# A change to a kernel

A Trainium2 kernel in raw Bass. Each change is traced through the code before it is run; then its result is given, and at the end why.

## The inputs

From the reference program:

~~~python
D_MODEL = 1024
BATCH = 1
SEQ = 256
DEPTH = 1
DEC_BATCH = 1
DEC_SEQ = 64
PAST_LEN = 512
CHUNK = 64
EPS = 1e-6
D_S5 = 512
S5_GROUP = 16
S5_GROUPS = D_S5 // S5_GROUP
S5_STATE = 64
ML_HEADS = 4
ML_HEAD_DIM = 128
D_ML = ML_HEADS * ML_HEAD_DIM
N_EXPERTS = 32
TOP_K = 4
D_FF = 1024
SWIGLU_LIMIT = 7.0
SWIGLU_ALPHA = 1.702
MOE_BLOCK = 128
D_IN = D_S5 + 4 * D_ML + 2 * ML_HEADS + 2 * D_MODEL
kernel_name = 'hybrid_s5_mlstm_moe_stream_step'
~~~

The reference program's inputs, by name, type and shape:

~~~text
x_prompt: float32 [1, 256, 1024]
x_sample: float32 [1, 64, 1024]
state_s5_re: float32 [1, 1, 32, 64]
state_s5_im: float32 [1, 1, 32, 64]
state_ml_C: float32 [1, 1, 4, 128, 128]
state_ml_n: float32 [1, 1, 4, 128]
state_ml_m: float32 [1, 1, 4]
norm_mix: float32 [1, 1024]
w_in: float32 [1, 1024, 4616]
b_ig: float32 [1, 4]
b_fg: float32 [1, 4]
s5_a_re: float32 [1, 32, 64]
s5_a_im: float32 [1, 32, 64]
s5_log_dt: float32 [1, 32]
s5_b_re: float32 [1, 32, 64, 16]
s5_b_im: float32 [1, 32, 64, 16]
s5_c_re: float32 [1, 32, 16, 64]
s5_c_im: float32 [1, 32, 16, 64]
s5_d: float32 [1, 512]
w_s5_glu: float32 [1, 512, 2048]
ml_gn: float32 [1, 512]
w_ml_out: float32 [1, 512, 1024]
w_out: float32 [1, 1024, 1024]
norm_moe: float32 [1, 1024]
w_router: float32 [1, 1024, 32]
b_router: float32 [1, 32]
w_gate_up: float32 [1, 32, 1024, 2048]
b_gate_up: float32 [1, 32, 2048]
w_down: float32 [1, 32, 1024, 1024]
b_down: float32 [1, 32, 1024]
norm_final: float32 [1024]
~~~

## The kernel

This version passes the check below. Parts that the changes do not touch are left out, as marked.

~~~python
from contextlib import ExitStack
import numpy as np
import concourse.bass as bass
from concourse import mybir
P = 128
ALU = mybir.AluOpType
ACT = mybir.ActivationFunctionType
AX_X = mybir.AxisListType.X
F32 = mybir.dt.float32
BF16 = mybir.dt.bfloat16
I32 = mybir.dt.int32
U32 = mybir.dt.uint32
D = 1024
DK = D // P
TP, TS = 256, 64
T = TP + TS
TILES = [(0, 128), (128, 128), (256, 64)]
# ... lines 18 to 21 left out
NJ = S5G * S5P // P
H, HD = 4, 128
NE, TOPK, FF = 32, 4, 1024
FK = FF // P
SLOT = 64
MAXB = -(-T // SLOT)
# ... lines 28 to 38 left out
C_ID, C_TRI, C_ONE, C_SLOT, C_EXP = 0, 128, 256, 384, 512
C_KEEP = 544
# ... lines 41 to 44 left out
CHUNK = 2048
WIDE = 2 * CHUNK
# ... lines 47 to 74 left out
def hybrid_stream_step(nc, a, out):
    with ExitStack() as ctx:
# ... lines 77 to 79 left out
        def S(name):
            if name not in sems:
                sems[name] = ctx.enter_context(nc.semaphore(name))
            return sems[name]
        class Order:
            def __init__(self, eng, name):
                self.eng, self.sem, self.count = eng, S(name), 0
            def start(self, ins):
                self.count += 1
                ins.then_inc(self.sem, 1)
            def wait(self):
                self.eng.wait_ge(self.sem, self.count)
            def __call__(self, ins):
                self.start(ins)
                self.wait()
        FIRST = CHUNKS * WIDE
        big = sb("big", [P, FIRST + 3 * DK * T + 4 * T])
        ring, after = big[:, 0:FIRST], big[:, FIRST:]
        m2 = sb("m2", [P, 12288])
        acc = sb("acc", [P, 3, D])
        uT = sb("uT", [P, 4, T])
        bgu3 = sb("bgu3", [P, 2 * FF], BF16)
        cst = sb("cst", [P, C_KEEP])
        vc = sb("vc", [P, 16])
        st = sb("st", [P, 24])
# ... lines 105 to 107 left out
        cum = sb("cum", [1, NE + 1], I32)
        cumf = sb("cumf", [1, 4, NE + 1])
        psum = ctx.enter_context(nc.psum_tensor("psum", [P, 8, 512], F32))
        PJ = [psum[:, 0], psum[:, 1], psum[:, 4], psum[:, 5]]
        GB, UB, DB, HB, XB, PTB, CB = 0, 1, 2, 3, 4, 5, 6
        XT = (2, 6, 4)
        LB, RB = (5, 2, 7), (3, 6, 2)
        LAST = (CB, GB, DB)
        ident = cst[:, C_ID:C_ID + P]
        ones = cst[:, C_ONE:C_ONE + P]
        def flat(t):
            n = len(t.shape)
            if n == 2:
                return t[:, :]
            names = " ".join("abcde"[:n - 1])
            return t.rearrange(f"p {names} -> p ({names})")
        def cut(ap, *dims):
            names = "abcde"[:len(dims)]
            return ap.rearrange(f"p ({' '.join(names)}) -> p {' '.join(names)}", **dict(zip(names, dims)))
# ... lines 127 to 151 left out
        wg = r.take(DK, 32)
# ... lines 153 to 155 left out
        bnat, bpad = w.take(2, NJ, S5C), w.take(2, NJ, 32)
# ... lines 157 to 194 left out
        osb = w.take(512)
# ... lines 196 to 198 left out
        pt = w.take(T)
# ... lines 200 to 205 left out
        square2 = cut(m2[:, 0:3 * D], 3, D)
        bd3 = cut(w.take(D // 2).bitcast(BF16), 1, D)[0:3 * NE, 0]
        nfb = nmb
# ... lines 209 to 247 left out
        for g in range(4):
            groups.append([(4, 0, w_glu[:, :, 256 * g:256 * g + 256]),
                           (4, 256, w_glu[:, :, D + 256 * g:D + 256 * g + 256])])
# ... lines 251 to 310 left out
                row = 4 * (c - GU_CHUNKS) * P
                src = a["w_down"][0, bass.ds(e, 1), row:row + 4 * P, :].rearrange("a (p k) n -> p (a k n)", k=4)
            eng.dma_start(dst, src).then_inc(S(f"w_landed{k}"), 16)
        @block.sync
# ... lines 315 to 325 stand in the diff
                    dst = cut(wr[:, g % 3], kk, CHUNK // kk)[:, :, c0:c0 + src.shape[2]]
                    sp.dma_start(dst, src).then_inc(S(f"slot_landed{g % 3}"), 16)
                if g == 0:
                    for n, x in ((A_RE, a["s5_a_re"][0]), (A_IM, a["s5_a_im"][0]), (H0R, a["state_s5_re"][0, 0]), (H0I, a["state_s5_im"][0, 0])):
# ... lines 330 to 336 stand in the diff
                    for k, x in enumerate((a["s5_c_re"][0], a["s5_c_im"][0])):
                        sp.dma_start(cnat[:, k], x.rearrange("g c s -> (g c) s").rearrange("(q r) s -> r q s", r=P)).then_inc(S("cnat_landed"), 16)
                    sp.dma_start(c0n, a["state_ml_C"][0, 0].rearrange("h v k -> v h k")).then_inc(S("c0_landed"), 16)
                    sp.dma_start(n0n, a["state_ml_n"][0, 0]).then_inc(S("c0_landed"), 16)
                    sp.dma_start(wg[:, :, 0:H], w_in[:, :, GATE0:GATE0 + H]).then_inc(S("wg_landed"), 16)
                    sp.dma_start(wg[:, :, H:2 * H], w_in[:, :, GATE0 + H:GATE0 + 2 * H]).then_inc(S("wg_landed"), 16)
# ... lines 343 to 346 left out
                    sp.dma_start(flat(prm[0:4, NRM + 1:NRM + 3, :]), a["norm_moe"][0].rearrange("(c q) -> c q", q=2 * P)).then_inc(S("nm_landed"), 16)
# ... lines 348 to 356 left out
                if g == 23:
                    sp.wait_ge(S("hT_read"), NC)
                    sp.wait_ge(S("cn_ready"), NC)
# ... lines 360 to 366 stand in the diff
                if g == 23:
                    sp.wait_ge(S("pj_done"), T_ML)
                    sp.dma_start(wrt, a["w_router"][0].rearrange("(k p) e -> p k e", p=P)).then_inc(S("wrt_landed"), 16)
# ... lines 370 to 383 left out
            def load_expert(turn_, r, peeled=False):
                e = turn_ * TURN + r
                if r != 1 or not peeled:
                    before = sp.value_load(cum[0:1, bass.ds(e - 1, 1)], min_val=0, max_val=NE * MAXB)
# ... lines 388 to 390 left out
                before = sp.value_load(cum[0:1, bass.ds(e, 1)], min_val=1, max_val=NE * MAXB)
# ... lines 392 to 399 left out
            for i, (t0, n) in enumerate(TILES):
                sp.wait_ge(S("y_ready"), i + 1)
                sp.dma_start(y_rows[i], acc[0:n, i, :]).then_inc(S("y_stored"), 16)
            sp.wait_ge(S("y_stored"), 48)
        @block.tensor
        def _(pe):
            def turn(dst, src, n):
                return pe.transpose(dst, src, ident[0:n, 0:n])
            def head(h, n):
                c = C_HEAD - C_KEEP + h * P
# ... lines 410 to 414 left out
            def project(j, g, kk, rhs, col):
# ... lines 416 to 418 left out
                w = cut(wr[:, g % 3], kk, CHUNK // kk)
# ... lines 420 to 422 left out
            def project_v(j, chunks):
# ... lines 424 to 426 left out
                for n, c in enumerate(chunks):
                    for k in range(DK):
                        for hp in range(2):
                            w = cut(wr[:, (6 + hp) % 3], DK, CHUNK // DK)
                            mm = pe.matmul(bank(j)[half(hp), n * 2 * HD:(n + 1) * 2 * HD], xnT[:, k, c * CH:(c + 1) * CH], w[:, k, :],
                                           start=(k == 0), stop=(k == DK - 1), skip_group_check=True)
# ... lines 433 to 522 left out
            def natural(n):
# ... lines 524 to 528 left out
                for i, c in enumerate(range(2 * n, min(2 * n + 2, NC))):
                    for a_ in range(2):
                        for hp in range(2):
                            mm = pe.matmul(psum[half(hp), 6 + n % 2, (2 * i + a_) * HD:(2 * i + a_ + 1) * HD],
                                           kT[:, 2 * hp + a_, c * CH:(c + 1) * CH], ident, start=True, stop=True, skip_group_check=True)
                mm.then_inc(S("nat_done"), 1)
            def scores(a_):
                if a_ == 0:
                    pe.wait_ge(S("nat_read"), 3)
                for c in range(NC):
                    for hp in range(2):
                        mm = pe.matmul(psum[half(hp), 6 + a_, c * CH:(c + 1) * CH], kT[:, 2 * hp + a_, c * CH:(c + 1) * CH],
                                       qT[:, 2 * hp + a_, c * CH:(c + 1) * CH], start=True, stop=True, skip_group_check=True)
# ... lines 542 to 544 left out
            def chunk(c):
                if c > 0:
# ... lines 547 to 550 left out
                    for a_ in range(2):
                        for hp in range(2):
                            h = 2 * hp + a_
                            mm = pe.matmul(psum[half(hp), 4, cols(a_)], qT[:, h, c * CH:(c + 1) * CH], state[:, h, :],
                                           start=True, stop=True, skip_group_check=True)
# ... lines 556 to 561 left out
                for a_ in range(2):
                    for hp in range(2):
                        mm = pe.matmul(psum[:, 6 + hp, cols(a_)], kn[half(hp), c, a_, :], vw[half(hp), a_, :],
                                       start=True, stop=True, skip_group_check=True)
# ... lines 566 to 571 left out
                for a_ in range(2):
                    for hp in range(2):
                        mm = pe.matmul(psum[half(hp), 2 + hp, cols(a_)], wt[half(hp), a_, c, :], vn[half(hp), c, a_, :],
                                       start=True, stop=True, skip_group_check=True)
# ... lines 576 to 593 left out
                for n in range(4):
                    mm = turn(psum[0:NJ, 2, n * P:(n + 1) * P], fin[:, n, :], P)
                mm.then_inc(S("finT"), 1)
            steps = dict(s5_columns=s5_columns, gate_part=gate_part, gate_sum=gate_sum, state_in=state_in,
# ... lines 598 to 604 stand in the diff
                    mm = turn(psum[:, 2 + 2 * i + k // 4, (k % 4) * P:(k % 4) * P + n], xn[0:n, i, k * P:(k + 1) * P], n)
                mm.then_inc(S("xT"), 1)
# ... lines 607 to 612 stand in the diff
                if 12 <= j < 16:
                    project_v(j, ((0, 1), (2,), (3,), (4,))[j - 12])
                else:
                    project(j, j // 2, DK, xnT, (j % 2) * P)
# ... lines 617 to 645 left out
            wo = [wo0] + [cut(wr[:, g % 3], DK, 256) for g in range(G_OUT, G_OUT + 3)]
            def rows_out(i, gg):
                t0, n = TILES[i]
# ... lines 649 to 656 left out
                for k in range(DK):
                    for at in range(0, P, n):
                        c = at // n * w
                        mm = pe.matmul(PJ[j % 2][at:at + n, 0:w], gS[:, k, t0:t0 + n], wo[gg][:, k, c:c + w],
                                       start=(k == 0), stop=(k == DK - 1), skip_group_check=True)
                mm.then_inc(S("pj_done"), 1)
            def x1_turned(i, ks, b, rows_):
                n = TILES[i][1]
                pe.wait_ge(S("x1_ready"), rows_)
                for k in ks:
                    at = (k - ks[0]) * n
                    mm = turn(psum[:, b + at // 512, at % 512:at % 512 + n], acc[0:n, i, k * P:(k + 1) * P], n)
                mm.then_inc(S("xmT"), 1)
            def logits(i, ks):
                n = TILES[i][1]
                for k in ks:
                    mm = pe.matmul(psum[0:n, LB[i], 0:NE], xT[i][:, k, :], wrt[:, k, :],
                                   start=(k == 0), stop=(k == DK - 1), skip_group_check=True)
                return mm
            def rank(i, b):
                n, nb = TILES[i][1], TILES[b][1]
# ... lines 678 to 724 left out
            def combine(g, i):
                t0, n = TILES[i]
# ... lines 727 to 729 left out
                pe.wait_ge(S("added"), 6 * g + (2 * i + 2))
                pe.sem_inc(S("combine_go"), 1)
                for hf in range(2):
                    s64 = slice(SLOT * hf, SLOT * hf + SLOT)
                    mm = pe.matmul(psum[0:n, CB + hf, :], pt[s64, t0:t0 + n], osb[s64, :], start=True, stop=True)
                mm.then_inc(S("combined"), 1)
# ... lines 736 to 742 left out
            def expert(turn_, r):
                e = turn_ * TURN + r
                first = pe.value_load(cum[0:1, bass.ds(e, 1)], min_val=0, max_val=NE * MAXB)
                end = pe.value_load(cum[0:1, bass.ds(e + 1, 1)], min_val=1, max_val=NE * MAXB)
                with pe.Fori(first, end) as g:
                    pe.wait_ge(S("gu_read"), 2 * g + 2)
                    pe.wait_ge(S("xe_ready"), g + 1)
                    for c in range(GU_CHUNKS):
                        pe.wait_ge(S(f"w_landed{slot(r, c)}"), 16 * loads(turn_, r, c))
                        for k in range(2):
                            for gu in range(2):
                                for hf in range(2):
                                    base = slot(r, c) * WIDE + k * CHUNK + gu * FF + hf * 512
                                    mm = pe.matmul(psum[SLOT * hf:SLOT * hf + SLOT, GB + gu, :], xeT[:, GU_CHUNKS * k + c, :], big[:, base:base + 512],
                                                   start=(c + k == 0), stop=(c == GU_CHUNKS - 1 and k == 1), skip_group_check=True)
                                if c == GU_CHUNKS - 1 and k == 1 and gu == 0:
                                    mm.then_inc(S("gate_done"), 1)
                            if c == GU_CHUNKS - 1 and k == 0:
                                pe.wait_ge(S("csel_ready"), g + 1)
                                for gu in range(2):
                                    for hf in range(2):
                                        base = gu * FF + hf * 512
                                        pe.matmul(psum[SLOT * hf:SLOT * hf + SLOT, GB + gu, :], csel, bgu3[0:3 * NE, base:base + 512],
                                                  start=False, stop=False, skip_group_check=True)
# ... lines 767 to 770 left out
                    for i, (t0, n) in enumerate(TILES):
                        mm = turn(psum[:, PTB, t0:t0 + n], pw[0:n, i, :], n)
# ... lines 773 to 780 left out
                    for hf in range(2):
                        mm = pe.matmul(psum[SLOT * hf:SLOT * hf + SLOT, DB, :], csel, bd3[:, hf * 512:(hf + 1) * 512],
                                       start=True, stop=False, skip_group_check=True)
                    mm.then_inc(S("csel_used"), 1)
                    for c in range(DN_CHUNKS):
                        k_down = slot(r, GU_CHUNKS + c)
                        pe.wait_ge(S(f"w_landed{k_down}"), 16 * loads(turn_, r, GU_CHUNKS + c))
                        for m in range(4):
# ... lines 789 to 792 left out
                            for hf in range(2):
                                base = k_down * WIDE + m * D + hf * 512
                                mm = pe.matmul(psum[SLOT * hf:SLOT * hf + SLOT, DB, :], hT[:, m, c, :], big[:, base:base + 512],
                                               start=False, stop=(c == DN_CHUNKS - 1 and m == 3), skip_group_check=True)
# ... lines 797 to 799 left out
                    expert(turn_, r)
            blocks = pe.value_load(cum[0:1, NE:NE + 1], min_val=1, max_val=NE * MAXB)
            pe.wait_ge(S("osb_ready"), blocks + 1)
            pe.wait_ge(S("pt_ready"), blocks + 1)
# ... lines 804 to 813 stand in the diff
            def deviation(i, n, squares):
                act.wait_ge(S("ss"), squares)
                nc.scalar.activation(st[0:n, 6 + i:7 + i], st[0:n, i:i + 1], ACT.Sqrt, bias=st[0:n, 13:14], scale=1.0 / D).then_inc(S("rms"), 1)
            nc.scalar.preload_act_table(ACT.Sqrt)
            for i, (t0, n) in enumerate(TILES):
                act.wait_ge(S(f"x_landed{i}"), 16)
                nc.scalar.activation(xn[0:n, i, :], acc[0:n, i, :], ACT.Square, accum_out=st[0:n, i:i + 1]).then_inc(S("ss"), 1)
# ... lines 821 to 850 left out
            def sines(q):
# ... lines 852 to 855 left out
                sine(sn[:, js, TP:T], sn[:, js, 0:TS], ACT.Sin, scale=2 * PI_IN).then_inc(S("sines"), 1)
                act.wait_ge(S("sines"), 5 * q + 2)
                sine(ct[:, js, TP:T], ct[:, js, 0:TS], ACT.Sin, bias=quarter, scale=-2 * PI_IN).then_inc(S("sines"), 1)
# ... lines 859 to 861 left out
            def state_in(_):
                act.wait_ge(S("setup_turned"), SETUP_STATE)
                do(nc.scalar.copy(cn0[:, :, 0:HD], cut(psum[:, 6, :], H, HD)))
                nc.scalar.copy(cn0[:, :, HD], psum[:, 7, 0:H]).then_inc(S("setup_read"), 1)
            def c_matrix(_):
                act.wait_ge(S("setup_turned"), SETUP_C)
                do(nc.scalar.copy(flat(ctt[:, 0]), psum[:, 6, :]))
                nc.scalar.mul(flat(ctt[:, 1]), psum[:, 7, :], -1.0).then_inc(S("setup_read"), 1)
            def b_matrix(_):
                act.wait_ge(S("setup_turned"), SETUP_B)
                do(nc.scalar.copy(flat(btz[:, 0]), psum[:, 6, :]))
                do(nc.scalar.copy(flat(btz[64:128, 1]), psum[0:64, 7, :]))
                do(nc.scalar.copy(flat(btz[0:64, 1]), psum[64:128, 7, :]))
# ... lines 875 to 879 left out
            def row_columns(_):
# ... lines 881 to 883 left out
                nc.scalar.copy(flat(dec), psum[:, 5, DEC_AT:DEC_AT + H * NC]).then_inc(S("cols_ready"), 1)
# ... lines 885 to 887 left out
            def natural(n):
                act.wait_ge(S("nat_done"), n + 1)
                c1 = min(2 * n + 2, NC)
                nc.scalar.copy(kn[:, 2 * n:c1], cut(psum[:, 6 + n % 2, 0:(c1 - 2 * n) * 2 * HD], c1 - 2 * n, 2, HD)).then_inc(S("nat_read"), 1)
# ... lines 892 to 894 left out
            def states_out(s):
                act.wait_ge(S("co_done"), s + 1)
                nc.scalar.copy(flat(stage[s][0]), psum[:, 6, :]).then_inc(S("co_read"), 1)
# ... lines 898 to 917 left out
            for j in range(T_GLU):
# ... lines 919 to 927 left out
                elif j < 16:
                    c0, n = ((0, 2), (2, 1), (3, 1), (4, 1))[j - 12]
                    act.wait_ge(S("pj_done"), j + 1)
                    nc.scalar.copy(vn[:, c0:c0 + n, :, 0:HD], cut(bank(j)[:, 0:n * 2 * HD], n, 2, HD)).then_inc(S(f"pj_free{j % 2}"), 1)
# ... lines 932 to 977 left out
            for q in range(3):
                r32 = slice(q * NE, (q + 1) * NE)
                nc.scalar.copy(sel[r32], ident[r32, r32][:, :, None].to_broadcast([NE, NE, SLOT])).then_inc(S("sel_ready"), 1)
# ... lines 981 to 985 left out
            def root_table():
                do(nc.scalar.activation(st[0:1, 12:13], ones[0:1, 0:1], ACT.Sqrt))
            root_table()
            def normalised(i):
                n = TILES[i][1]
                act.wait_ge(S("inv_ready"), i + 1)
                x, inv = halves(acc[0:n, i, :]), st[0:n, 9 + i:10 + i]
                nc.scalar.activation(cut(parts[0:n, 0, i, :], 2, D // 2), x, ACT.Copy, scale=inv).then_inc(S("hi_ready"), 1)
                nc.scalar.activation(cut(xm[i][0:n, :], 2, D // 2), x, ACT.Copy, scale=inv).then_inc(S("xm_ready"), 1)
            for i in range(2):
                act.wait_ge(S("x1_ready"), 4 * i + 4)
                nc.scalar.activation(xm[i], acc[:, i, :], ACT.Square, accum_out=st[:, i:i + 1]).then_inc(S("ss"), 1)
# ... lines 998 to 1001 left out
            s64 = slice(0, TS)
            act.wait_ge(S("x1_ready"), 10)
            nc.scalar.activation(scr2[0][s64], acc[s64, 2, 0:512], ACT.Square, accum_out=st[s64, 2:3]).then_inc(S("ss"), 1)
            act.wait_ge(S("ss"), 6)
            do(nc.scalar.activation(st[s64, 14:15], st[s64, 2:3], ACT.Identity, bias=st[s64, 13:14], scale=1.0 / D))
            middle(1, P)
            act.wait_ge(S("x1_ready"), 11)
            nc.scalar.activation(scr2[1][s64, 0:256], acc[s64, 2, 512:768], ACT.Square, accum_out=st[s64, 15:16]).then_inc(S("ss"), 1)
            act.wait_ge(S("ss"), 7)
            do(nc.scalar.activation(st[s64, 16:17], st[s64, 15:16], ACT.Identity, bias=st[s64, 14:15], scale=1.0 / D))
            act.wait_ge(S("x1_ready"), 12)
            nc.scalar.activation(scr2[1][s64, 256:512], acc[s64, 2, 768:1024], ACT.Square, accum_out=st[s64, 17:18]).then_inc(S("ss"), 1)
            act.wait_ge(S("ss"), 8)
            nc.scalar.activation(st[s64, 8:9], st[s64, 17:18], ACT.Sqrt, bias=st[s64, 16:17], scale=1.0 / D).then_inc(S("rms"), 1)
            normalised(2)
            middle(2, TS)
            for i, (t0, n) in enumerate(TILES):
# ... lines 1019 to 1021 left out
                nc.scalar.activation(f8[:, 4:8], t8[:, 0:4], ACT.Exp, bias=f8[:, 8:9], accum_out=f8[:, 9:10]).then_inc(S("top_exp"), 1)
            act.wait_ge(S("cum_ready"), 1)
            nc.scalar.preload_act_table(ACT.Sigmoid)
            with act.Fori(0, NE) as e:
                first = act.value_load(cum[0:1, bass.ds(e, 1)], min_val=0, max_val=NE * MAXB)
                end = act.value_load(cum[0:1, bass.ds(e + 1, 1)], min_val=1, max_val=NE * MAXB)
                with act.Fori(first, end) as g:
                    act.wait_ge(S("gu_read"), 2 * g + 3)
                    nc.scalar.activation(sg, gm, ACT.Sigmoid, scale=ALPHA).then_inc(S("sg_ready"), 1)
                    act.wait_ge(S("turned"), 2 * g + 1)
                    nc.scalar.activation(flat(hT[:, 0:2]), psum[:, HB, 0:2 * P], ACT.Copy).then_inc(S("lo_ready"), 1)
                    act.wait_ge(S("chunks_used"), CHUNKS * g + 2 * CHUNKS)
                    act.wait_ge(S("combined"), 3 * g + 3)
# ... lines 1035 to 1049 stand in the diff
                for par in range(2):
                    c = C_PAR - C_KEEP + par
                    do(nc.gpsimd.tensor_scalar(cpad[:, k, :, par, :], cnat[:, k], cst2[:, c:c + 1], None, ALU.mult))
            pool.sem_inc(S("cpad_ready"), 1)
            pool.wait_ge(S("xnT_ready"), 3)
            nc.gpsimd.memset(vn[:, :, :, HD:HD + 1], 1.0).then_inc(S("vn_ones"), 1)
            def s5_in(j):
# ... lines 1057 to 1070 left out
                tt(hh[:, o, 1, :], hh[:, o, 1, :], ptmp[:, 1, :], ALU.add).then_inc(S("h_ready"), 1)
                pool.wait_ge(S("h_ready"), j + 1)
            def chunk(c):
# ... lines 1074 to 1080 left out
                nc.gpsimd.tensor_tensor(vw, vn[:, c], wcol[:, 1, c, :][:, :, None].to_broadcast([P, 2, HD + 1]),
# ... lines 1082 to 1093 left out
            for name, n in (("cur_set", 1), ("added", 2), ("gu_read", 2), ("lo_ready", 1), ("hi_copied", 1), ("gathered", 1),
# ... lines 1095 to 1097 left out
            do(nc.gpsimd.memset(pt, 0.0))
# ... lines 1099 to 1102 left out
            with pool.Fori(0, NE) as e:
                first = pool.value_load(cum[0:1, bass.ds(e, 1)], min_val=0, max_val=NE * MAXB)
                end = pool.value_load(cum[0:1, bass.ds(e + 1, 1)], min_val=1, max_val=NE * MAXB)
# ... lines 1106 to 1108 left out
                with pool.Fori(first, end) as g:
# ... lines 1110 to 1113 left out
                    for i in range(3):
                        ts(pb[:, i, :], cst[:, C_SLOT:C_SLOT + SLOT], cur[:, i:i + 1], None, ALU.is_equal).then_inc(S("pool_p"), 1)
# ... lines 1116 to 1128 left out
                    for i in range(3):
                        ts(pw[:, i, :], cst[:, C_SLOT:C_SLOT + P], cur[:, i:i + 1], cur[:, 3 + i:4 + i],
                           ALU.is_equal, ALU.mult).then_inc(S("pool_pw"), 1)
# ... lines 1132 to 1136 left out
        def _(dve):
            v = nc.vector
            do = Order(dve, "dve_order")
            def inverse_rms(i, n, k):
                dve.wait_ge(S("rms"), 3 * k + i + 1)
                do(v.reciprocal(st[0:n, 9 + i:10 + i], st[0:n, 6 + i:7 + i]))
                return st[0:n, 9 + i:10 + i]
            def scaled(i):
                n = TILES[i][1]
# ... lines 1146 to 1159 stand in the diff
                                ALU.mult).then_inc(S("xnT_ready"), 1)
            def q(k):
                return prm[:, k, :]
            dve.wait_ge(S("factors"), 1)
            dt = prm[:, LDT, 2:4][:, :, None].to_broadcast([NJ, 2, S5P])
            v.tensor_tensor(cut(q(X0), 2, S5P), cut(q(A_RE), 2, S5P), dt, ALU.mult).then_inc(S("angles"), 1)
            do(v.tensor_tensor(cut(q(DAI), 2, S5P), cut(q(A_IM), 2, S5P), dt, ALU.mult))
            do(v.tensor_scalar(q(X1), q(DAI), 1.0 / TWO_PI, ROUND, ALU.mult, ALU.add))
            do(v.tensor_scalar(q(X1), q(X1), ROUND, None, ALU.subtract))
            do(v.scalar_tensor_tensor(out=q(RED), in0=q(X1), scalar=-PI2_A, in1=q(DAI), op0=ALU.mult, op1=ALU.add))
            do(v.scalar_tensor_tensor(out=q(RED), in0=q(X1), scalar=-PI2_B, in1=q(RED), op0=ALU.mult, op1=ALU.add))
            do(v.scalar_tensor_tensor(out=q(RED), in0=q(X1), scalar=-PI2_C, in1=q(RED), op0=ALU.mult, op1=ALU.add))
# ... lines 1172 to 1174 left out
            do(v.tensor_scalar(q(X2), q(X2), TWO_PI / 4, None, ALU.add))
# ... lines 1176 to 1181 left out
            do(v.tensor_tensor(q(DEN), q(DEN), q(X2), ALU.add))
# ... lines 1183 to 1186 left out
            do(v.tensor_tensor(q(FR), q(FR), q(X2), ALU.add))
# ... lines 1188 to 1192 left out
            dve.sem_inc(S("prm_ready"), 1)
            def s5_columns(_):
                dve.wait_ge(S("prmT"), 1)
# ... lines 1196 to 1202 stand in the diff
                    do(v.tensor_tensor(btmp2[:, n], bnat[:, k], f, ALU.mult))
                for par in range(2):
                    s, c = slice(64 * par, 64 * par + 64), slice(S5C * par, S5C * par + S5C)
                    do(v.tensor_tensor(bpad[s, 0, :, c], btmp2[s, 0], btmp2[s, 1], ALU.subtract))
                    do(v.tensor_tensor(bpad[s, 1, :, c], btmp2[s, 2], btmp2[s, 3], ALU.add))
                dve.sem_inc(S("bpad_ready"), 1)
            def moe_norm(_):
                dve.wait_ge(S("nm_turned"), 1)
                v.tensor_copy(flat(nmc), psum[:, 2, 0:NJ]).then_inc(S("nmc_ready"), 1)
            def doubled(x, k, m):
                def span(b):
                    return x[:, :, b:b + m]
                by = x[:, :, m - 1:m].to_broadcast([P, x.shape[1], m])
                do(v.tensor_tensor(span(m), span(0), by, ALU.add))
                do(v.tensor_scalar(k, span(m), ROUND, ROUND, ALU.add, ALU.subtract))
# ... lines 1218 to 1232 left out
            def gate_scan(_):
# ... lines 1234 to 1236 left out
                seg = cst2[0:H, C_SEG - C_KEEP:C_SEG - C_KEEP + T]
                do(v.tensor_tensor_scan(R[R_B], seg, R[R_LF], 0.0, ALU.mult, ALU.add))
                do(v.tensor_tensor_scan(R[R_M][:, 0:TP], R[R_LF][:, 0:TP], R[R_IG][:, 0:TP], 0.0, ALU.add, ALU.max))
                do(v.tensor_tensor_scan(R[R_M][:, TP:T], R[R_LF][:, TP:T], R[R_IG][:, TP:T], bcol[0:H, 1:2], ALU.add, ALU.max))
# ... lines 1241 to 1244 left out
                do(v.tensor_tensor(wi[:, 1:NCP, :], al[:, 1:NCP, :], m[:, 0:NCP - 1, CH - 1:CH].to_broadcast([H, NCP - 1, CH]), ALU.add))
                do(v.tensor_scalar(wi[:, NCP, :], al[:, NCP, :], bcol[0:H, 1:2], None, ALU.add))
                do(v.tensor_tensor(by_chunk(R_WE), by_chunk(R_A), al[:, :, CH - 1:CH].to_broadcast([H, NC, CH]), ALU.add))
                dve.sem_inc(S("wexp"), 1)
            def decay_matrix(a_):
                dve.wait_ge(S("dm_done"), a_ + 1)
                mask = cst2[:, C_CAUSAL - C_KEEP:C_CAUSAL - C_KEEP + CH][:, None, :].to_broadcast([P, NC, CH])
                v.tensor_tensor(wt[:, a_], cut(psum[:, 6 + a_, 0:T], NC, CH), mask, ALU.add).then_inc(S("dm_read"), 1)
            def s5_in(j):
# ... lines 1254 to 1264 left out
                do.wait()
                do.start(v.tensor_tensor(zz[:, b, 0, :], zz[:, b, 0, :], dtmp[:, 0, :], ALU.add))
# ... lines 1267 to 1273 left out
                do.wait()
# ... lines 1275 to 1280 left out
            def weigh(a_):
                dve.wait_ge(S("sc_done"), a_ + 1)
                dve.wait_ge(S("wt_ready"), a_ + 1)
                v.tensor_tensor(flat(wt[:, a_]), psum[:, 6 + a_, 0:T], flat(wt[:, a_]), ALU.mult).then_inc(S("st_ready"), 1)
# ... lines 1285 to 1288 left out
            def chunk(c):
# ... lines 1290 to 1293 left out
                else:
# ... lines 1295 to 1299 left out
                    do.wait()
# ... lines 1301 to 1309 left out
                for hp in range(2):
                    r64 = slice(CH * hp, CH * hp + CH)
                    inner = cut(psum[r64, 2 + hp, 0:2 * (HD + 1)], 2, HD + 1)
                    if c == 0:
                        do.start(v.tensor_copy(num[r64], inner))
                    else:
                        do.start(v.tensor_tensor(num[r64], num[r64], inner, ALU.add))
                do.wait()
# ... lines 1318 to 1324 left out
                do(v.tensor_tensor(hn, num[:, :, 0:HD], d2[:, :, None].to_broadcast([P, 2, HD]), ALU.mult))
                for a_ in range(2):
                    do.start(v.bn_stats(bns[:, a_, :], hn[:, a_, :]))
                do.wait()
                for a_ in range(2):
                    do.start(v.bn_aggr(mv[:, a_, :], bns[:, a_, :]))
                do.wait()
                v.tensor_scalar(d2, mv[:, :, 1], EPS, None, ALU.add).then_inc(S("var_ready"), 1)
# ... lines 1333 to 1337 left out
                do.wait()
                dve.sem_inc(S("hn_ready"), 1)
            def turn(c):
# ... lines 1341 to 1346 left out
                do.wait()
# ... lines 1348 to 1367 left out
            for i in range(DK):
# ... lines 1369 to 1371 left out
                    v.tensor_tensor(bias, bias, bias3[i // 2 - 1], ALU.subtract).then_inc(S("bias_rest"), 1)
                dve.wait_ge(S("pj_done"), j + 1)
                if i > 1:
                    dve.wait_ge(S("mix_ready"), i - 1)
# ... lines 1376 to 1382 stand in the diff
                if i == 1:
                    dve.wait_ge(S("logits"), 1)
                src = cut(flat(psum[:, b:b + 2, :])[:, 0:n * len(ks)], len(ks), n)
                v.tensor_copy(xT[i][:, ks[0]:ks[-1] + 1, :], src).then_inc(S("xT_ready"), 1)
            def residual(i, gg):
                n = TILES[i][1]
# ... lines 1389 to 1391 left out
                for at in range(0, P, n):
                    c = 256 * gg + at // n * w
                    x = acc[0:n, i, c:c + w]
                    do.start(v.tensor_tensor(x, x, PJ[j % 2][at:at + n, 0:w], ALU.add))
                do.wait()
                dve.sem_inc(S(f"pj_free{j % 2}"), 1)
                dve.sem_inc(S("x1_ready"), 1)
            def inverse(i):
                inverse_rms(i, TILES[i][1], 1)
                dve.sem_inc(S("inv_ready"), 1)
            def first_rest(i):
                n = TILES[i][1]
# ... lines 1404 to 1406 left out
            def last_rest(i):
                n = TILES[i][1]
                dve.wait_ge(S("mid_ready"), i + 1)
                v.tensor_tensor(parts[0:n, 2, i, :], xm[i][0:n, :], parts[0:n, 1, i, :], ALU.subtract).then_inc(S("parts_ready"), 1)
            exps = cst[:, C_EXP:C_EXP + NE]
            def of(i):
                n = TILES[i][1]
                return [n] + [x[0:n] for x in top[i]]
            def choose(i):
                n, lg, t8, i8, f8 = of(i)
                dve.wait_ge(S("logits"), i + 1)
                do(v.scalar_tensor_tensor(out=lg, in0=psum[0:n, LB[i], 0:NE], scalar=st[0:n, 9 + i:10 + i], in1=brt[0:n, :],
                                          op0=ALU.mult, op1=ALU.add))
# ... lines 1420 to 1423 left out
                for k in range(TOPK):
                    if k == 0:
                        do(v.tensor_scalar(m, exps[0:n, :], f8[:, 0:1], None, ALU.is_equal))
                    else:
                        do(v.scalar_tensor_tensor(out=m, in0=exps[0:n, :], scalar=f8[:, k:k + 1], in1=m, op0=ALU.is_equal, op1=ALU.add))
                dve.sem_inc(S("mask_ready"), 1)
                v.tensor_scalar(f8[:, 8:9], t8[:, 0:1], -1.0, None, ALU.mult).then_inc(S("top_ready"), 1)
            def rank_table(i):
                n = TILES[i][1]
                dve.wait_ge(S("ranks"), i + 1)
                do(v.scalar_tensor_tensor(out=tab[0:n, :, i], in0=psum[0:n, RB[i], 0:NE], scalar=1.0, in1=msk[0:n, i, :],
                                          op0=ALU.add, op1=ALU.mult))
# ... lines 1436 to 1476 left out
            for i in range(3):
                do.start(v.tensor_scalar(pb[:, i, :], cst[:, C_SLOT:C_SLOT + SLOT], tab[:, 0, i:i + 1], None, ALU.is_equal))
            do.wait()
# ... lines 1480 to 1482 left out
            do(v.tensor_scalar(cumf[:, 0, 1:], cnt, float(SLOT), 1.0, ALU.is_gt, ALU.add))
            for b in range(2, MAXB):
                do(v.scalar_tensor_tensor(out=cumf[:, (b - 1) % 2, 1:], in0=cnt, scalar=float(b * SLOT), in1=cumf[:, b % 2, 1:],
                                          op0=ALU.is_gt, op1=ALU.add))
            do(v.tensor_tensor_scan(cumf[:, 2, 1:], ones[0:1, 0:NE], cumf[:, (MAXB - 2) % 2, 1:], 0.0, ALU.mult, ALU.add))
            do(v.tensor_copy(cum[:, :], cumf[:, 2, :]))
            dve.sem_inc(S("cum_ready"), 1)
            def x_columns(g):
                dve.wait_ge(S("gathered"), g + 2)
                v.tensor_tensor(xeT, cut(psum[:, XB, :], DK, SLOT), nmc[:, 1, :][:, :, None].to_broadcast([P, DK, SLOT]),
                                ALU.mult).then_inc(S("xe_ready"), 1)
            def add(g, i):
                n = TILES[i][1]
                dve.wait_ge(S("combined"), 3 * g + (i + 1))
                for hf in range(2):
                    x = acc[0:n, i, hf * 512:(hf + 1) * 512]
                    v.tensor_tensor(x, x, psum[0:n, CB + hf, :], ALU.add).then_inc(S("added"), 1)
# ... lines 1500 to 1503 left out
            with dve.Fori(0, NE) as e:
                first = dve.value_load(cum[0:1, bass.ds(e, 1)], min_val=0, max_val=NE * MAXB)
                end = dve.value_load(cum[0:1, bass.ds(e + 1, 1)], min_val=1, max_val=NE * MAXB)
                with dve.Fori(first, end) as g:
                    for i in range(3):
                        add(g, i)
# ... lines 1510 to 1517 left out
                    v.scalar_tensor_tensor(out=flat(hm), in0=um, scalar=1.0, in1=sg, op0=ALU.add, op1=ALU.mult).then_inc(S("hm_ready"), 1)
                    dve.wait_ge(S("pt_done"), g + 2)
                    v.tensor_copy(pt, psum[:, PTB, 0:T]).then_inc(S("pt_ready"), 1)
# ... lines 1521 to 1541 stand in the diff
        "s5_c_re", "s5_c_im", "s5_d", "w_s5_glu", "ml_gn", "w_ml_out", "w_out", "norm_moe", "w_router",
        "b_router", "w_gate_up", "b_gate_up", "w_down", "b_down", "norm_final"]
_STATES = [(1, 1, S5G, S5P), (1, 1, S5G, S5P), (1, 1, H, HD, HD), (1, 1, H, HD), (1, 1, H)]
_OUTS = [(1, TP, D), (1, TS, D)] + _STATES + _STATES
def kernel(**inputs):
# ... lines 1547 to 1552 left out
    for name in _INS + ["consts"]:
        x = shape_constants() if name == "consts" else _np.ascontiguousarray(inputs[name])
# ... lines 1555 to 1560 left out
~~~

## The check

Each version is built for the chip and then run in the instruction-level simulator with its race detector on. The run must end, and the outputs must be finite and agree with the reference within bounds. A version can fail by a data race, a semaphore race, a deadlock, NaN or inf, wrong values, a read of memory that it has not written, or a refusal by the build. The simulator fills memory that was never written with NaN and refuses most reads of bytes that still belong to an earlier tile.

## Change 1, to the kernel above

~~~diff
--- before.py
+++ after.py
@@ -315,11 +315,12 @@
         def _(sp):
             for i, (t0, n) in enumerate(TILES):
                 sp.dma_start(acc[0:n, i, :], x_rows[i]).then_inc(S(f"x_landed{i}"), 16)
-            sp.dma_start(cst[:, :], a["consts"][:, 0:C_KEEP]).then_inc(S("cst_landed"), 16)
             sp.dma_start(vecs[0:8, :], a["norm_mix"][0].rearrange("(k p) -> k p", p=P)).then_inc(S("vecs_landed"), 16)
             sp.dma_start(vecs[8:12, :], a["s5_d"][0].rearrange("(k p) -> k p", p=P)).then_inc(S("vecs_landed"), 16)
             sp.dma_start(vecs[12:16, :], a["ml_gn"][0].rearrange("(k p) -> k p", p=P)).then_inc(S("vecs_landed"), 16)
             for g, dmas in enumerate(groups):
+                if g == 1:
+                    sp.dma_start(cst[:, P:C_KEEP], a["consts"][:, P:C_KEEP]).then_inc(S("cst_landed"), 16)
                 if g >= 3:
                     sp.wait_ge(S("group_used"), g - 2)
                 for kk, c0, src in dmas:
@@ -330,7 +331,7 @@
                         sp.dma_start(prm[:, n, :], by_tile(x)).then_inc(S("prm_landed"), 16)
                     sp.dma_start(prm[:, LDT, 0:2], a["s5_log_dt"][0].rearrange("(j g) -> j g", g=2)).then_inc(S("prm_landed"), 16)
                 if g == 2:
-                    sp.wait_ge(S("wg_zero"), 1)
+                    sp.wait_ge(S("filled"), 3)
                     sp.dma_start(cst2, a["consts"][:, C_KEEP:C_ALL]).then_inc(S("cst2_landed"), 16)
                     for k, x in enumerate((a["s5_b_re"][0], a["s5_b_im"][0])):
                         sp.dma_start(bnat[:, k], x.rearrange("g s c -> (g s) c").rearrange("(j r) c -> r j c", r=P)).then_inc(S("bnat_landed"), 16)
@@ -360,7 +361,7 @@
                     sp.wait_ge(S("co_read"), 4)
                     for i, (t0, n) in enumerate(TILES):
                         sp.dma_start(acc[0:n, i, :], x_rows[i]).then_inc(S("res_landed"), 16)
-                    sp.dma_start(nfb, a["norm_final"].rearrange("(a d) -> a d", a=1).to_broadcast([P, D])).then_inc(S("nfb_landed"), 16)
+                    sp.dma_start(nfb, a["norm_final"].rearrange("(a d) -> a d", a=1).to_broadcast([P, D])).then_inc(S("res_landed"), 16)
                 if g == 25:
                     sp.wait_ge(S("pj_done"), T_OUT)
                     sp.dma_start(brt, a["b_router"][0:1, :].to_broadcast([P, NE])).then_inc(S("wrt_landed"), 16)
@@ -598,7 +599,7 @@
                          c_matrix=c_matrix, b_matrix=b_matrix, row_columns=row_columns, decay_matrix=decay_matrix,
                          s5_in=s5_in, s5_out=s5_out, natural=natural, scores=scores, chunk=chunk, turn=turn_chunk,
                          states_out=states_out, s5_out_states=s5_out_states, moe_norm=moe_norm)
-            pe.wait_ge(S("cst_landed"), 16)
+            pe.wait_ge(S("filled"), 2)
             for i, (t0, n) in enumerate(TILES):
                 pe.wait_ge(S("xn_ready"), i + 1)
                 for k in range(DK):
@@ -607,6 +608,7 @@
                 if i == 0:
                     pe.wait_ge(S("vecs_landed"), 48)
                     turn(psum[:, 0, 0:16], vecs, 16).then_inc(S("vcT"), 1)
+            pe.wait_ge(S("cst_landed"), 16)
             pe.wait_ge(S("xnT_ready"), 3)
             pe.wait_ge(S("vc_ready"), 1)
             for j in range(T_GLU):
@@ -804,10 +806,15 @@
             pe.wait_ge(S("added"), 6 * blocks + 2)
             pe.sem_inc(S("combine_go"), 1)
             for i, (t0, n) in enumerate(TILES):
+                if i == 2:
+                    for hf in range(2):
+                        pe.matmul(psum[0:n, LAST[i] + hf, :], ident[:, 0:n], acc[:, i, hf * 512:(hf + 1) * 512],
+                                  start=True, stop=False, skip_group_check=True)
                 for hf in range(2):
                     s64 = slice(SLOT * hf, SLOT * hf + SLOT)
-                    mm = pe.matmul(psum[0:n, LAST[i] + hf, :], pt[s64, t0:t0 + n], osb[s64, :], start=True, stop=True)
-                mm.then_inc(S("combined"), 1)
+                    mm = pe.matmul(psum[0:n, LAST[i] + hf, :], pt[s64, t0:t0 + n], osb[s64, :], start=(i < 2), stop=True,
+                                   skip_group_check=True)
+                mm.then_inc(S("sums"), 1)
         @block.scalar
         def _(act):
             do = Order(act, "act_order")
@@ -1035,15 +1042,26 @@
                     nc.scalar.activation(osb, psum[:, DB, :], ACT.Copy).then_inc(S("osb_ready"), 1)
             root_table()
             for i, (t0, n) in enumerate(TILES):
-                act.wait_ge(S("acc_ready"), i + 1)
-                nc.scalar.activation(square2[0:n, i, :], acc[0:n, i, :], ACT.Square, accum_out=st[0:n, i:i + 1]).then_inc(S("ss"), 1)
+                if i == 2:
+                    act.wait_ge(S("sums"), 3)
+                else:
+                    act.wait_ge(S("acc_ready"), i + 1)
+                x = cut(acc[:, i, :], 2, 512) if i < 2 else psum[0:n, LAST[i]:LAST[i] + 2, :]
+                nc.scalar.activation(cut(square2[0:n, i, :], 2, 512), x, ACT.Square, accum_out=st[0:n, i:i + 1]).then_inc(S("ss"), 1)
                 deviation(i, n, 8 + i + 1)
             act.wait_ge(S("states_stored"), 160)
         @block.gpsimd
         def _(pool):
             do = Order(pool, "pool_order")
-            nc.gpsimd.memset(wg, 0.0).then_inc(S("wg_zero"), 1)
-            nc.gpsimd.memset(bpad, 0.0).then_inc(S("bpad_zero"), 1)
+            nc.gpsimd.memset(ident, 1.0).then_inc(S("filled"), 1)
+            pool.wait_ge(S("filled"), 1)
+            nc.gpsimd.affine_select(ident, ident, [[-1, P]], ALU.is_equal, 0.0, base=0, channel_multiplier=1).then_inc(S("filled"), 1)
+            pool.wait_ge(S("filled"), 2)
+            nc.gpsimd.memset(wg, 0.0).then_inc(S("filled"), 1)
+            pool.wait_ge(S("filled"), 3)
+            nc.gpsimd.memset(bpad, 0.0).then_inc(S("filled"), 1)
+            pool.wait_ge(S("filled"), 4)
+            do(nc.gpsimd.memset(acc[TS:P, 2, :], 0.0))
             pool.wait_ge(S("cnat_landed"), 32)
             pool.wait_ge(S("cst2_landed"), 16)
             for k in range(2):
@@ -1146,14 +1164,12 @@
                 inv = inverse_rms(i, n, 0)
                 v.tensor_scalar(xn[0:n, i, :], acc[0:n, i, :], inv, None, ALU.mult).then_inc(S("xn_ready"), 1)
             v.memset(st[:, 13:14], EPS).then_inc(S("eps_set"), 1)
-            scaled(0)
-            scaled(1)
+            for i in range(3):
+                scaled(i)
             dve.wait_ge(S("vcT"), 1)
             v.tensor_copy(vc[:, :], psum[:, 0, 0:16]).then_inc(S("vc_ready"), 1)
             dve.wait_ge(S("vc_ready"), 1)
             for i, (t0, n) in enumerate(TILES):
-                if i == 1:
-                    scaled(2)
                 dve.wait_ge(S("xT"), i + 1)
                 src = cut(flat(psum[:, 2 + 2 * i:4 + 2 * i, :]), DK, P)[:, :, 0:n]
                 v.tensor_tensor(xnT[:, :, t0:t0 + n], src, vc[:, 0:DK][:, :, None].to_broadcast([P, DK, n]),
@@ -1196,7 +1212,7 @@
                 v.tensor_copy(flat(pcol), psum[:, 2, 0:6 * NJ]).then_inc(S("pcol_ready"), 1)
                 dve.wait_ge(S("pcol_ready"), 1)
                 dve.wait_ge(S("bnat_landed"), 32)
-                dve.wait_ge(S("bpad_zero"), 1)
+                dve.wait_ge(S("filled"), 4)
                 fr = pcol[:, M_FR, :][:, :, None].to_broadcast([P, NJ, S5C])
                 fi = pcol[:, M_FI, :][:, :, None].to_broadcast([P, NJ, S5C])
                 for n, (f, k) in enumerate(((fr, 0), (fi, 1), (fr, 1), (fi, 0))):
@@ -1376,7 +1392,7 @@
                 v.tensor_tensor(gtmp[i % 2], bank(j)[:, 0:T], gM[:, i, :], ALU.mult).then_inc(S(f"pj_free{j % 2}"), 1)
                 dve.wait_ge(S(f"pj_free{j % 2}"), j // 2 + 1)
                 v.tensor_tensor(gS[:, i, :], gS[:, i, :], gtmp[i % 2], ALU.add).then_inc(S("mix_ready"), 1)
-            dve.wait_ge(S("res_landed"), 48)
+            dve.wait_ge(S("res_landed"), 64)
             def turned_rows(i, ks, b, done):
                 n = TILES[i][1]
                 dve.wait_ge(S("xmT"), done)
@@ -1521,21 +1537,19 @@
                     x_columns(g + 1)
                     dve.wait_ge(S("turned"), 2 * g + 2)
                     v.tensor_copy(flat(hT[:, 2:4]), psum[:, UB, 0:2 * P]).then_inc(S("hi_copied"), 1)
-            blocks = dve.value_load(cum[0:1, NE:NE + 1], min_val=1, max_val=NE * MAXB)
-            dve.wait_ge(S("nfb_landed"), 16)
-            def last_adds(i):
-                n = TILES[i][1]
-                dve.wait_ge(S("combined"), 3 * blocks + (i + 1))
+            for i in range(2):
+                dve.wait_ge(S("sums"), i + 1)
                 for hf in range(2):
-                    x = acc[0:n, i, hf * 512:(hf + 1) * 512]
-                    v.tensor_tensor(x, x, psum[0:n, LAST[i] + hf, :], ALU.add).then_inc(S("added"), 1)
-                dve.wait_ge(S("added"), 6 * blocks + (2 * i + 4))
+                    x = acc[:, i, hf * 512:(hf + 1) * 512]
+                    do.start(v.tensor_tensor(x, x, psum[:, LAST[i] + hf, :], ALU.add))
+                do.wait()
                 dve.sem_inc(S("acc_ready"), 1)
-            for i in range(3):
-                last_adds(i)
             for i, (t0, n) in enumerate(TILES):
                 inv = inverse_rms(i, n, 2)
-                v.scalar_tensor_tensor(out=acc[0:n, i, :], in0=acc[0:n, i, :], scalar=inv, in1=nfb[0:n, :],
+                if i == 2:
+                    dve.wait_ge(S("sums"), 3)
+                x = acc[0:n, i, :] if i < 2 else flat(psum[0:n, LAST[i]:LAST[i] + 2, :])
+                v.scalar_tensor_tensor(out=acc[0:n, i, :], in0=x, scalar=inv, in1=nfb[0:n, :],
                                        op0=ALU.mult, op1=ALU.mult).then_inc(S("y_ready"), 1)
 _INS = ["x_prompt", "x_sample", "state_s5_re", "state_s5_im", "state_ml_C", "state_ml_n", "state_ml_m",
         "norm_mix", "w_in", "b_ig", "b_fg", "s5_a_re", "s5_a_im", "s5_log_dt", "s5_b_re", "s5_b_im",
~~~

### Trace

1. The hunks, in order.
 - sp start: the `cst` load moves to `g == 1` and covers only columns `P:C_KEEP` (128 to 543). Columns 0 to 127 (`ident`) are no longer loaded.
 - sp `g == 2`: the wait is now `filled` 3 in place of `wg_zero` 1.
 - sp `nfb` load: it increments `res_landed` in place of `nfb_landed`.
 - PE start: it waits `filled` 2, and `cst_landed` moves after the x transposes.
 - PE tail: for tile 2, two matmuls `ident[:, 0:n]` by `acc[:, 2, ...]` go into banks 2 and 3. The pt/osb matmuls then run with start False, and `sums` replaces `combined`.
 - ACT tail: tile 2 squares from PSUM banks 2 to 3.
 - Pool start: identity build, chained `filled` 1 to 4, and a zero of `acc[64:128, 2, :]`.
 - DVE start: all three `scaled` calls come first. The `bpad` wait becomes `filled` 4 and the `res_landed` wait 64.
 - DVE tail: adds for tiles 0 and 1 only; tile 2 is read from PSUM in the last multiply.

2. Who writes `ident` before PE reads it? Pool runs `memset(ident, 1.0)`, waits `filled` 1, then `affine_select(ident, ident, [[-1, P]], ALU.is_equal, 0.0, base=0, channel_multiplier=1)`. The affine value is p - f. At p=0, f=0 it is 0, so the 1.0 is kept. At p=5, f=6 it is -1, so the fill 0.0 lands. At p=127, f=127 the 1.0 is kept. The result is the identity, provided the select keeps its input where the comparison holds; the Trainium skill does not say how the instruction treats its arguments. The operands are SBUF, which GpSimd may use. PE waits `filled` 2, the increment on the select.

3. Can `filled` 2, 3 or 4 be met by another increment? Printed increments: `ident` memset, wait 1, select, wait 2, `wg` memset, wait 3, `bpad` memset, wait 4. Each is issued only after the previous count has arrived, so value v means exactly the first v instructions. sp's 3 means `wg` is zero before its two loads; DVE's 4 means `bpad` is zero.

4. Does the later `cst` load overlap the identity or leave a reader early? `cst[:, P:C_KEEP]` starts at column 128, while `ident` is `cst[:, 0:128]`, so they are disjoint. The first PE work, the transposes in the `xT` loop and `turn(psum[:, 0, 0:16], vecs, 16)`, reads only `ident[0:n, 0:n]`. PE then waits `cst_landed` 16 before the projections. ACT's printed reads of `ones` and `ident`, and DVE's of C_EXP and C_SLOT, come late in the kernel. Any early wait on `cst_landed` by ACT or DVE would be in left-out lines; the target 16 remains right with one DMA.

5. Can the start deadlock? sp at `g == 1` has no wait. At `g == 2` it waits `filled` 3, and Pool's first external wait (`cnat_landed` 32) comes after all fills. `cnat` is issued by sp after that wait. No cycle.

6. Does calling `scaled(2)` early block anything? It needs `rms` 3, which ACT makes from `x_landed2` and `eps_set`. `eps_set` is incremented on DVE before the loop. PE's `xn_ready` 1, 2, 3 come in order, and `vcT` follows PE's tile 0. DVE no longer needs PE for any `scaled`. The x transposes use banks 2-3, 4-5, 6-7, with the vector turn in bank 0, so no reuse arises.

7. `res_landed`: three x loads and the `nfb` load make 4 x 16 = 64, and DVE waits 64, the full total. The Trainium skill's DMA page warns that a partial count on a shared semaphore does not name a DMA; the full total does. The last multiply on DVE follows that wait in its stream, so dropping `nfb_landed` leaves the read of `nfb` covered. No other printed wait names `res_landed`.

8. Tail counts. In the loop DVE raises `added` 6 per block and Pool seeds 2. With blocks = B, the total is 6B + 2 once `add(B-1, 2)` is complete. PE waits `6 * blocks + 2`, so every write to `acc[0:64, 2]` has ended before PE reads it. ACT's `combined` wait in block g is 3g + 3, at most 3B, which the loop itself reaches; no printed wait needs the removed 3B+1 to 3B+3 or the removed later `added` values. Nor does any other printed line wait on `nfb_landed`, `wg_zero` or `bpad_zero`.

9. Are rows 64 to 127 of `acc[:, 2]` ever unwritten when PE reads them? x tile 2 has 64 rows, so no DMA in print covers them. Pool's `do(nc.gpsimd.memset(acc[TS:P, 2, :], 0.0))` writes them. Pool later raises `cpad_ready` and supplies values that the chain to the tail depends on, so the write precedes the read. The stationary `ident[64:128, 0:64]` is zero there, so any finite content contributes 0.

10. Could that memset race with another user of `acc`? x is loaded again at the `res_landed` group after `co_read` 4, `hT_read` and `cn_ready`, which hints that `acc` may hold other data in between. The views are in left-out lines, so this stays open. Against these printed accesses it is disjoint: the loads, ACT's squares and DVE's `scaled` touch `acc[0:64, 2]`. It runs near the start of Pool's stream, before Pool's `cnat_landed` wait, but that place alone does not order it against a reuse of `acc` by another engine. Finite leftovers there are harmless by step 9.

11. Shapes and flags of the tile 2 group. `ident[:, 0:64]` is K=128, M=64; moving is [128, 512]; output is `psum[0:64, 2]`, then bank 3. Start True clears the bits of that bank over quadrants 0 and 1 and overwrites. The pt/osb matmul has the same 64 rows and 512 columns with start False, so it adds. Banks 2 and 3 are separate, so the second start does not clear the first group. Result: acc + pt.T @ osb, the old sum.

12. Does the mixture of K=128 and K=64 raise a row-tile conflict? Bank 3 receives a matmul over all rows, then one on rows 64 to 127; bank 2 gets all rows, then 0 to 63. The full-height matmul occupies every row group, so it is not a separate concurrent tile beside the K=64 one, and no bank receives both 0-63 and 64-127 matmuls. Matmuls complete in program order, so `sums` on the last covers all.

13. Were banks 2 and 3 free? The last osb copy of bank DB raised `osb_ready` and PE waits `blocks + 1`; ACT's copy of HB comes earlier in its FIFO. Closed.

14. ACT tail. Tiles 0 and 1 wait `acc_ready` 1 and 2. Tile 2 waits `sums` 3, the final count. Input `psum[0:64, 2:4, :]` is [64, 2, 512], output `cut(square2[...], 2, 512)` the same. A PSUM source is legal for ScalarE. Tile 0's input is [128, 2, 512], also matched. `ss` targets 9, 10, 11 are unchanged, since there is still one increment per tile.

15. DVE tail. Adds wait `sums` 1 and 2, then banks 6/7 and 0/1 are read; PE meanwhile writes 0/1 or 2/3, never the pair being read. `do.wait()` precedes `acc_ready`. For tile 2, `inverse_rms` waits `rms` 9, which follows ACT's read of banks 2 and 3 through `ss` 11, so the two engines do not meet on the bank. The multiply has one PSUM tensor, `flat(...)` [64, 1024], and one SBUF tensor, `nfb[0:64]`. It writes `acc[0:64, 2]` after `sums` 3, when PE's read of `acc` is over.

16. Weighing. No fault was found in the printed lines. What remains is the argument form of `affine_select` and the hidden aliasing of `acc`. The riskiest new access is PE's read of `acc[:, 2, ...]`; it is closed by `pe.wait_ge(S("added"), 6 * blocks + 2)` for rows 0 to 63 and by Pool's memset for the rest. The forecast is a pass.

Verdict before the run: it passes the check (chance of passing: 84 in 100).

### Result

The version passed the check. It also gave the right result on a Trainium2 chip.

## Why change 1 passed

A near version failed with a semaphore race:

~~~text
SemaphoreRace: DVE (I-4409) waits for semaphore $125 res_landed >= 48, which can be met by SP (I-142) (incremented it to 16), SP (I-143) (incremented it to 32), SP (I-144) (incremented it to 48) and also by SP (I-143) (incremented it to 32), SP (I-144) (incremented it to 48), SP (I-145) (incremented it to 64): on hardware the wait may pass after either.
~~~

From that version to this one:

~~~diff
--- before.py
+++ after.py
@@ -1393,5 +1393,5 @@
                 dve.wait_ge(S(f"pj_free{j % 2}"), j // 2 + 1)
                 v.tensor_tensor(gS[:, i, :], gS[:, i, :], gtmp[i % 2], ALU.add).then_inc(S("mix_ready"), 1)
-            dve.wait_ge(S("res_landed"), 48)
+            dve.wait_ge(S("res_landed"), 64)
             def turned_rows(i, ks, b, done):
                 n = TILES[i][1]
@@ -1538,5 +1538,4 @@
                     dve.wait_ge(S("turned"), 2 * g + 2)
                     v.tensor_copy(flat(hT[:, 2:4]), psum[:, UB, 0:2 * P]).then_inc(S("hi_copied"), 1)
-            dve.wait_ge(S("res_landed"), 64)
             for i in range(2):
                 dve.wait_ge(S("sums"), i + 1)
~~~

The place most easily broken is the move of the `nfb` load onto `res_landed`. That semaphore now receives four DMAs of 16: three x tiles and `nfb`. The near version still had `dve.wait_ge(S("res_landed"), 48)` before the residual adds, with a wait for 64 only in the tail. With four DMAs in flight, the message says 48 "can be met by" I-142, I-143 and I-144, and also by I-143, I-144 and I-145. The last is likely the `nfb` load, since it reaches 64. An x tile could then still be landing when DVE adds into `acc`.

The rule is in the message and in the Trainium skill's page on DMA: DMAs finish independently, so a partial count on a semaphore shared by DMAs in flight together names no particular DMA. The version here waits for 64, the full total, before any residual add. That one wait covers the x tiles and, by DVE's own order, the later read of `nfb`, so the tail wait could go. In the kernel before the change, 48 was itself the full total, because `nfb` had its own `nfb_landed`.

The tail sum for tile 2 holds as well: `pe.wait_ge(S("added"), 6 * blocks + 2)` orders PE's read of `acc`, and Pool's memset fills rows 64 to 127.

The trace in hindsight. The forecast was right. Step 7 decided it: 4 x 16 = 64, the full total, with the warning on partial counts. Recounted and holding: `filled` 1 to 4, `added` 6B + 2, `ss` 9 to 11, `rms` 9 for tile 2, and the shapes [64, 2, 512]. Step 2 left the argument form of `affine_select` open, and the simulator and chip runs both gave right results with it. Step 10 left the aliasing of `acc` to left-out lines; the detector reported no race there. Step 9's claim that Pool's memset precedes PE's read rested partly on a chain in left-out lines. Step 4 left early `cst_landed` waits of ACT and DVE to such lines too.

To carry over. When a DMA is moved onto a semaphore that other DMAs already increment, raise every wait that can see it in flight to the new full total, unless it is issued only after the DMAs which that wait counts have landed; a later wait for the total does not mend an earlier partial one.
